# FFN down-projection: loading of the residual in single rows, and the moment at which finished partial sums are gathered between steps

A Trainium2 kernel in Tile, reviewed for correctness before it was run.

## The reference

~~~python
import numpy as np
import jax
import jax.numpy as jnp
from jax import lax
D_MODEL = 2048
BATCH = 1
SEQ = 512
DEPTH = 1
MEM_LEN = 256
EPS = 1e-6
NEG = -1e30
BIG = 1e30
NSA_HEADS = 8
NSA_KV_HEADS = 2
NSA_GROUP = NSA_HEADS // NSA_KV_HEADS
NSA_DK = 128
NSA_DV = 128
CMP_LEN = 32
CMP_STRIDE = 16
CMP_HIDDEN = 256
SEL_BLOCK = 64
SEL_TOP = 16
WINDOW = 512
NSA_QBLOCK = 64
GLA_HEADS = 4
GLA_DK = 128
GLA_DV = 256
GLA_GATE_RANK = 16
GLA_GATE_NORM = 16.0
GLA_CHUNK = 64
D_MIX = NSA_HEADS * NSA_DV + GLA_HEADS * GLA_DV
MEM_HEADS = 4
MEM_DH = 128
D_FF = -(-8 * D_MODEL // (3 * 256)) * 256
IN_SIZES = (
    NSA_HEADS * NSA_DK,
    NSA_KV_HEADS * NSA_DK, NSA_KV_HEADS * NSA_DV,
    NSA_KV_HEADS * NSA_DK, NSA_KV_HEADS * NSA_DV,
    NSA_KV_HEADS * NSA_DK, NSA_KV_HEADS * NSA_DV,
    3 * NSA_HEADS,
    GLA_HEADS * GLA_DK, GLA_HEADS * GLA_DK,
    GLA_HEADS * GLA_DV,
    GLA_GATE_RANK,
    GLA_HEADS * GLA_DV,
)
D_IN = sum(IN_SIZES)
kernel_name = 'hymba_nsa_gla_alibi_memory_block'
def rms_norm(u, g):
    uf = u.astype(jnp.float32)
    y = uf * lax.rsqrt(jnp.mean(uf * uf, axis=-1, keepdims=True) + EPS)
    return (y * g.astype(jnp.float32)).astype(u.dtype)
def alibi_slopes(n):
    return jnp.exp2(-8.0 * jnp.arange(1, n + 1, dtype=jnp.float32) / n)
def split_points():
    return np.cumsum(np.array(IN_SIZES))[:-1].tolist()
def nsa_mixer(q, k_cmp, v_cmp, k_slc, v_slc, k_win, v_win, gates,
              g_q, g_kc, g_ks, g_kw, pe_k, pe_v, w_ck1, w_ck2, w_cv1, w_cv2):
    f32 = jnp.float32
    B, T = q.shape[0], q.shape[1]
    HKV, G, QB = NSA_KV_HEADS, NSA_GROUP, NSA_QBLOCK
    n_cmp = (T - CMP_LEN) // CMP_STRIDE + 1
    n_sel = T // SEL_BLOCK
    n_top = min(SEL_TOP, n_sel)
    n_qb = T // QB
    ratio = SEL_BLOCK // CMP_STRIDE
    lead = CMP_LEN // CMP_STRIDE - 1
    tok = jnp.arange(n_cmp)[:, None] * CMP_STRIDE + jnp.arange(CMP_LEN)[None, :]
    def compress(u, pe, w1, w2):
        blk = u[:, tok] + pe[None, None, :, None, :]
        blk = blk.transpose(0, 1, 3, 2, 4).reshape(B, n_cmp, HKV, -1)
        return (jax.nn.silu(blk @ w1) @ w2).transpose(0, 2, 1, 3)
    kc = rms_norm(compress(k_cmp, pe_k, w_ck1, w_ck2), g_kc)
    vc = compress(v_cmp, pe_v, w_cv1, w_cv2)
    cmp_end = jnp.arange(n_cmp) * CMP_STRIDE + (CMP_LEN - 1)
    cmp_mid = jnp.arange(n_cmp).astype(f32) * CMP_STRIDE + 0.5 * (CMP_LEN - 1)
    r = np.arange(ratio + lead)
    st = CMP_STRIDE * (r - lead)
    ov = jnp.asarray((np.minimum(st + CMP_LEN, SEL_BLOCK) - np.maximum(st, 0)) / CMP_STRIDE, f32)
    sel_idx = jnp.arange(n_sel)[:, None] * ratio + jnp.asarray(r)[None, :]
    ksb = rms_norm(k_slc, g_ks).reshape(B, n_sel, SEL_BLOCK, HKV, NSA_DK).transpose(0, 3, 1, 2, 4)
    vsb = v_slc.reshape(B, n_sel, SEL_BLOCK, HKV, NSA_DV).transpose(0, 3, 1, 2, 4)
    pad_t = ((0, 0), (0, 0), (WINDOW, 0), (0, 0))
    kwp = jnp.pad(rms_norm(k_win, g_kw).transpose(0, 2, 1, 3), pad_t)
    vwp = jnp.pad(v_win.transpose(0, 2, 1, 3), pad_t)
    slopes = alibi_slopes(NSA_HEADS).reshape(HKV, G)
    sl5 = slopes[None, :, :, None, None]
    sl6 = slopes[None, :, :, None, None, None]
    jb = jnp.arange(n_sel)
    bi = jnp.arange(B)[:, None, None, None]
    hi = jnp.arange(HKV)[None, :, None, None]
    qn = rms_norm(q, g_q) * (NSA_DK ** -0.5)
    qs = qn.reshape(B, n_qb, QB, HKV, G, NSA_DK).transpose(1, 0, 3, 4, 2, 5)
    gs = gates.reshape(B, n_qb, QB, HKV, G, 3).transpose(1, 0, 3, 4, 2, 5)
    def block(args):
        c, qb, gb = args
        t = c * QB + jnp.arange(QB)
        s = jnp.einsum('bkgtd,bknd->bkgtn', qb, kc).astype(f32)
        vis = t[:, None] >= cmp_end[None, :]
        s = jnp.where(vis, s - sl5 * (t[:, None].astype(f32) - cmp_mid[None, :]), NEG)
        p = jax.nn.softmax(s, axis=-1)
        p = jnp.where(jnp.any(vis, axis=-1)[:, None], p, 0.0)
        o_cmp = jnp.einsum('bkgtn,bknd->bkgtd', p.astype(vc.dtype), vc)
        imp = jnp.pad(p.sum(2), ((0, 0), (0, 0), (0, 0), (lead, lead)))
        imp = jnp.einsum('bktjr,r->bktj', imp[..., sel_idx], ov)
        cur = (t // SEL_BLOCK)[:, None]
        forced = (jb == 0) | (jb == cur) | (jb == cur - 1)
        score = jnp.where(forced, BIG, jnp.where(jb <= cur, imp, NEG))
        top_s, top_i = lax.top_k(score, n_top)
        ks_g = ksb[bi, hi, top_i]
        vs_g = vsb[bi, hi, top_i]
        pos = top_i[..., None] * SEL_BLOCK + jnp.arange(SEL_BLOCK)
        tt = t[:, None, None]
        ok = (top_s > 0.5 * NEG)[..., None] & (pos <= tt)
        s = jnp.einsum('bkgtd,bktnsd->bkgtns', qb, ks_g).astype(f32)
        s = jnp.where(ok[:, :, None], s - sl6 * (tt - pos).astype(f32)[:, :, None], NEG)
        p = jax.nn.softmax(s.reshape(s.shape[:4] + (-1,)), axis=-1).reshape(s.shape)
        o_slc = jnp.einsum('bkgtns,bktnsd->bkgtd', p.astype(vs_g.dtype), vs_g)
        kw = lax.dynamic_slice_in_dim(kwp, c * QB, QB + WINDOW, axis=2)
        vw = lax.dynamic_slice_in_dim(vwp, c * QB, QB + WINDOW, axis=2)
        pos_w = c * QB - WINDOW + jnp.arange(QB + WINDOW)
        dw = t[:, None] - pos_w[None, :]
        okw = (dw >= 0) & (dw < WINDOW) & (pos_w >= 0)[None, :]
        s = jnp.einsum('bkgtd,bksd->bkgts', qb, kw).astype(f32)
        s = jnp.where(okw, s - sl5 * dw.astype(f32), NEG)
        p = jax.nn.softmax(s, axis=-1)
        o_win = jnp.einsum('bkgts,bksd->bkgtd', p.astype(vw.dtype), vw)
        return gb[..., 0:1] * o_cmp + gb[..., 1:2] * o_slc + gb[..., 2:3] * o_win
    out = lax.map(block, (jnp.arange(n_qb), qs, gs))
    return out.transpose(1, 0, 4, 2, 3, 5).reshape(B, T, NSA_HEADS, NSA_DV)
def gla_mixer(q, k, v, log_a):
    B, T, H, DK = q.shape
    DV = v.shape[-1]
    C = GLA_CHUNK
    n = T // C
    def chunks(u):
        return u.astype(jnp.float32).reshape(B, n, C, H, -1).transpose(1, 0, 3, 2, 4)
    causal = jnp.tril(jnp.ones((C, C), bool))[:, :, None]
    def step(S, inp):
        qc, kc, vc, ac = inp
        b = jnp.cumsum(ac, axis=2)
        decay = jnp.exp(jnp.where(causal, b[:, :, :, None, :] - b[:, :, None, :, :], -jnp.inf))
        attn = jnp.einsum('bhid,bhjd,bhijd->bhij', qc, kc, decay)
        o = (jnp.einsum('bhij,bhjv->bhiv', attn, vc)
             + jnp.einsum('bhid,bhdv->bhiv', qc * jnp.exp(b), S))
        b_end = b[:, :, -1:, :]
        S = (S * jnp.exp(b_end[:, :, 0, :, None])
             + jnp.einsum('bhjd,bhjv->bhdv', kc * jnp.exp(b_end - b), vc))
        return S, o
    S0 = jnp.zeros((B, H, DK, DV), jnp.float32)
    _, o = lax.scan(step, S0, (chunks(q), chunks(k), chunks(v), chunks(log_a)))
    return o.transpose(1, 0, 3, 2, 4).reshape(B, T, H, DV)
def hybrid_layer(x, mem, g_mix, w_in, b_nsa_gate, g_q, g_kc, g_ks, g_kw, pe_k, pe_v,
                 w_ck1, w_ck2, w_cv1, w_cv2, g_nsa_out, w_gk2, b_gk, g_gla_out, w_out,
                 g_cross, g_mem, w_cq, w_ck, w_cv, g_cq, g_ck, w_co, g_ffn, w_gu, w_down):
    B, T, _ = x.shape
    M = mem.shape[1]
    h = rms_norm(x, g_mix)
    (q, k_c, v_c, k_s, v_s, k_w, v_w, g_logit,
     q_l, k_l, v_l, a_l, r_l) = jnp.split(h @ w_in, split_points(), axis=-1)
    def heads(u, nh):
        return u.reshape(B, T, nh, -1)
    hkv = NSA_KV_HEADS
    gates = jax.nn.sigmoid(g_logit + b_nsa_gate).reshape(B, T, NSA_HEADS, 3)
    o_nsa = nsa_mixer(heads(q, NSA_HEADS), heads(k_c, hkv), heads(v_c, hkv), heads(k_s, hkv),
                      heads(v_s, hkv), heads(k_w, hkv), heads(v_w, hkv), gates,
                      g_q, g_kc, g_ks, g_kw, pe_k, pe_v, w_ck1, w_ck2, w_cv1, w_cv2)
    o_nsa = rms_norm(o_nsa, g_nsa_out).reshape(B, T, -1)
    log_a = jax.nn.log_sigmoid((a_l @ w_gk2 + b_gk).astype(jnp.float32)) / GLA_GATE_NORM
    o_gla = gla_mixer(heads(q_l, GLA_HEADS) * (GLA_DK ** -0.5), heads(k_l, GLA_HEADS),
                      heads(v_l, GLA_HEADS), heads(log_a, GLA_HEADS))
    o_gla = rms_norm(o_gla, g_gla_out).astype(x.dtype).reshape(B, T, -1) * jax.nn.silu(r_l)
    x = x + jnp.concatenate([o_nsa, o_gla], axis=-1) @ w_out
    hq = rms_norm(x, g_cross)
    hm = rms_norm(mem, g_mem)
    cq = rms_norm((hq @ w_cq).reshape(B, T, MEM_HEADS, MEM_DH), g_cq) * (MEM_DH ** -0.5)
    ck = rms_norm((hm @ w_ck).reshape(B, M, MEM_HEADS, MEM_DH), g_ck)
    cv = (hm @ w_cv).reshape(B, M, MEM_HEADS, MEM_DH)
    s = jnp.einsum('bthd,bmhd->bhtm', cq, ck).astype(jnp.float32)
    p = jax.nn.softmax(s, axis=-1).astype(cv.dtype)
    x = x + jnp.einsum('bhtm,bmhd->bthd', p, cv).reshape(B, T, -1) @ w_co
    hf = rms_norm(x, g_ffn)
    gg, uu = jnp.split(hf @ w_gu, 2, axis=-1)
    return x + (jax.nn.silu(gg) * uu) @ w_down
def setup_inputs(seed: int = 0) -> dict:
    key = jax.random.key(seed)
    keys = iter(jax.random.split(key, 40))
    L = DEPTH
    def nrm(shape, scale):
        return scale * jax.random.normal(next(keys), shape, jnp.float32)
    def gain(n):
        return 1.0 + nrm((L, n), 0.05)
    return {
        'x': nrm((BATCH, SEQ, D_MODEL), 1.0),
        'mem': nrm((BATCH, MEM_LEN, D_MODEL), 1.0),
        'g_mix': gain(D_MODEL),
        'w_in': nrm((L, D_MODEL, D_IN), D_MODEL ** -0.5),
        'b_nsa_gate': nrm((L, 3 * NSA_HEADS), 0.1),
        'g_q': gain(NSA_DK),
        'g_kc': gain(NSA_DK),
        'g_ks': gain(NSA_DK),
        'g_kw': gain(NSA_DK),
        'pe_k': nrm((L, CMP_LEN, NSA_DK), 0.5),
        'pe_v': nrm((L, CMP_LEN, NSA_DV), 0.5),
        'w_ck1': nrm((L, CMP_LEN * NSA_DK, CMP_HIDDEN), (CMP_LEN * NSA_DK) ** -0.5),
        'w_ck2': nrm((L, CMP_HIDDEN, NSA_DK), CMP_HIDDEN ** -0.5),
        'w_cv1': nrm((L, CMP_LEN * NSA_DV, CMP_HIDDEN), (CMP_LEN * NSA_DV) ** -0.5),
        'w_cv2': nrm((L, CMP_HIDDEN, NSA_DV), CMP_HIDDEN ** -0.5),
        'g_nsa_out': gain(NSA_DV),
        'w_gk2': nrm((L, GLA_GATE_RANK, GLA_HEADS * GLA_DK), GLA_GATE_RANK ** -0.5),
        'b_gk': nrm((L, GLA_HEADS * GLA_DK), 0.1),
        'g_gla_out': gain(GLA_DV),
        'w_out': nrm((L, D_MIX, D_MODEL), D_MIX ** -0.5),
        'g_cross': gain(D_MODEL),
        'g_mem': gain(D_MODEL),
        'w_cq': nrm((L, D_MODEL, MEM_HEADS * MEM_DH), D_MODEL ** -0.5),
        'w_ck': nrm((L, D_MODEL, MEM_HEADS * MEM_DH), D_MODEL ** -0.5),
        'w_cv': nrm((L, D_MODEL, MEM_HEADS * MEM_DH), D_MODEL ** -0.5),
        'g_cq': gain(MEM_DH),
        'g_ck': gain(MEM_DH),
        'w_co': nrm((L, MEM_HEADS * MEM_DH, D_MODEL), (MEM_HEADS * MEM_DH) ** -0.5),
        'g_ffn': gain(D_MODEL),
        'w_gu': nrm((L, D_MODEL, 2 * D_FF), D_MODEL ** -0.5),
        'w_down': nrm((L, D_FF, D_MODEL), D_FF ** -0.5),
    }
def reference(x, mem, g_mix, w_in, b_nsa_gate, g_q, g_kc, g_ks, g_kw, pe_k, pe_v,
              w_ck1, w_ck2, w_cv1, w_cv2, g_nsa_out, w_gk2, b_gk, g_gla_out, w_out,
              g_cross, g_mem, w_cq, w_ck, w_cv, g_cq, g_ck, w_co, g_ffn, w_gu, w_down):
    for l in range(DEPTH):
        x = hybrid_layer(x, mem, g_mix[l], w_in[l], b_nsa_gate[l], g_q[l], g_kc[l], g_ks[l],
                         g_kw[l], pe_k[l], pe_v[l], w_ck1[l], w_ck2[l], w_cv1[l], w_cv2[l],
                         g_nsa_out[l], w_gk2[l], b_gk[l], g_gla_out[l], w_out[l],
                         g_cross[l], g_mem[l], w_cq[l], w_ck[l], w_cv[l], g_cq[l], g_ck[l],
                         w_co[l], g_ffn[l], w_gu[l], w_down[l])
    return x
_drawn_inputs = setup_inputs
def setup_inputs(seed=0):
    import zlib
    import numpy as np
    out = dict(_drawn_inputs(seed))
    spreads = {}
    factors = {'b_nsa_gate': 3.769,
     'g_q': 2.798,
     'g_kc': 7.227,
     'g_ks': 4.789,
     'g_kw': 4.935,
     'b_gk': 3.853,
     'g_gla_out': 3.239,
     'g_cross': 8.0,
     'g_mem': 8.0,
     'g_cq': 8.0,
     'g_ck': 8.0,
     'g_ffn': 8.0}
    for name, (base, spread) in spreads.items():
        noise = np.random.default_rng([zlib.crc32(name.encode()), seed]).standard_normal(out[name].shape)
        drawn = base * np.exp(spread * noise) if base else spread * noise
        out[name] = jnp.asarray(drawn.astype(out[name].dtype))
    for name, factor in factors.items():
        out[name] = (out[name] * factor).astype(out[name].dtype)
    return out
~~~

## The kernel before

This version passed the check below.

Parts that the change does not touch are left out, as marked.

~~~python
import math
from contextlib import ExitStack
import numpy as np
import concourse.bass as bass
import concourse.tile as tile
from concourse import mybir
from concourse._compat import with_exitstack
F32 = mybir.dt.float32
F32R = mybir.dt.float32r
U32 = mybir.dt.uint32
AF = mybir.ActivationFunctionType
OP = mybir.AluOpType
AX = mybir.AxisListType
T = 512
D = 2048
KT = D // 128
MEM = 256
NT = T // 128
D_FF = 5632
NF = D_FF // 128
KP = KT // 2
NB = D_FF // 512
AHEAD = 150
EVICT = 170
NK = NF // 2
NH = 8
GH = 4
GATE_NORM = 16.0
EPS = 1e-6
HEAD_SCALE = 128.0 ** -0.5
LEVELS = (64, 32, 16, 8, 4, 2, 1)
UM = {s: 128 + 64 * n for n, s in enumerate(LEVELS)}
POFF = (0, 128, 384, 768)
PTB = 1
MIX_ORDER = (0, 1, 4, 5, 2, 3, 8, 9, 10, 11, 12, 6, 13, 14, 15, 7)
IN_ORDER = (1, 2, 8, 3, 9, 4, 10, 5, 11, 6, 12, 7, 13)
TOFF = (0, 512, 896, 1152)
W_SUM, W_NORM, W_LEVEL = 3, 2, 2
FIRST_SUM, LAST_SUM = 70, 576
X_AT = ("KV", (3, 12, 14, 7, 15, 13, 2, 1, 0, 8)), ("KS", (11, 4, 5, 6)), ("q1", (9,)), ("on", (10,))
OC = "M", "M", "on", "KV"
SV = {}
# ... lines 43 to 48 left out
NSV = _n
@with_exitstack
def hybrid_block(ctx: ExitStack, tc: tile.TileContext, x_t, mem_t, sv, cmat, umask, w_a, w_r67, w_v, w_vg, w_v3,
                 w_vsw, w_gk2, w_c1, w_c2, w_out, w_cq, w_ck, w_cv, w_co, w_gu, w_down, y_t):
    nc = tc.nc
    V, S, G, PE = nc.vector, nc.scalar, nc.gpsimd, nc.tensor
    const = ctx.enter_context(tc.tile_pool(name="const", bufs=1))
    held = ExitStack()
    pool_b = held.enter_context(tc.tile_pool(name="sbb", bufs=1))
    first = ExitStack()
    pool = first.enter_context(tc.tile_pool(name="sba", bufs=1, side="right"))
    LATE = {"X", "P", "PH", "PL", "Q", "n", "e", "st", "ss", "sm", "mn", "cf"}
    dram = ctx.enter_context(tc.tile_pool(name="dram", bufs=8, space=bass.MemoryType.DRAM))
    psp = ctx.enter_context(tc.tile_pool(name="ps", bufs=1, space=bass.MemoryType.PSUM))
    def sb(shape, tag, bufs, dt=F32):
        return (pool_b if tag in LATE else pool).tile(shape, dt, name=tag, tag=tag, bufs=bufs)
# ... lines 65 to 70 left out
    ones_r = pool.tile([128, 128], F32R, name="ones_r")
    for tag, bufs in (("KV", 12), ("on", 3), ("q1", 2), ("rs", 1)):
        sb([128, 512], tag, bufs)
    cm = pool.tile([128, 640], F32, name="cm")
    vc = pool.tile([96, 256], F32R, name="vc")
# ... lines 76 to 78 left out
    def bank(tag):
        return psp.tile([128, 512], F32, name=tag, tag=tag, bufs={"mm": 3, "s": 2, "t": 2, "o": 1}[tag])
    BUFS = {"X": 32, "KV": 12, "M": 4, "Q": 4, "st": 6, "e": 2, "q1": 2, "n": 3, "on": 3, "rs": 1, "ss": 1}
# ... lines 82 to 84 left out
    def mm(*args, **kw):
        last_mm[0] = PE.matmul(*args, **kw)
    class Flows:
        def __init__(self):
# ... lines 89 to 98 left out
        def tick(self):
            self.now += 1
            while self.marks and self.marks[0][0] <= self.now:
                self.marks.pop(0)[1]()
            for f in list(self.live):
# ... lines 104 to 111 left out
    td = [dram.tile([128, 2048], F32, name="td", tag="td", bufs=NK) for kp in range(NK)]
    def add_quarters(j, accumulate):
        dst = [td[i % NK][:, 1024 * (i // NK):1024 * (i // NK) + 1024] for i in (j, j - NK)]
        def go():
# ... lines 116 to 119 left out
            tc.add_manual_dep(i.ins, last_mm[0].ins.name,
# ... lines 121 to 123 left out
    gu0 = [dram.tile([128, 2048], F32, name="gu0", tag="gu0", bufs=KP) for kp in range(KP)]
    def add_block(kp, k):
        d = gu0[kp]
        def go():
# ... lines 128 to 133 left out
            tc.add_manual_dep(i.ins, last_mm[0].ins.name,
# ... lines 135 to 153 left out
    class Weights:
# ... lines 155 to 160 left out
        def load(self):
# ... lines 162 to 168 left out
            for b in range(0, n, self.step):
                c = slice(b, min(b + self.step, n))
                nc.sync.dma_start(raw[:, c], self.src[:, a + c.start:a + c.stop])
                split(hi[:, c], lo[:, c], raw[:, c])
            self.parts.append((hi, lo))
# ... lines 174 to 185 left out
    held_vecs = const.tile([128, 192], F32, name="vecs")
    vecs = held_vecs[:, :NSV]
    ident = const.tile([128, 128], F32, name="ident")
    gates = pool.tile([128, NT, 24], F32, name="gates")
    fold = pool.tile([128, 64], F32, name="fold")
    nc.sync.dma_start(vecs, sv)
    S.preload_act_table_set("natural_log_exp_and_others")
    dist, cdist = cm[:, 0:512], cm[:, 512:640]
# ... lines 194 to 197 left out
    ones = pool.tile([128, 64], F32, name="ones")
# ... lines 199 to 212 left out
    def column_sums(sq, cols=T, tag="n", ps="s", wait=1):
# ... lines 214 to 216 left out
        ps = bank(ps)[:, :cols]
        mm(ps, ones_r, hi, start=True, stop=False)
        mm(ps, ones_r, lo, start=False, stop=True)
        return ps
    def token_norm(ss, n, cols=T):
# ... lines 222 to 225 left out
    def token_norm_col(ss, n, tiles, more=None):
        ps = bank("s")
        for i in range(tiles):
            mm(ps[:, i:i + 1], ss[:, 128 * i:128 * i + 128], one, start=True, stop=more is None)
            if more is not None:
                mm(ps[:, i:i + 1], more[:, 128 * i:128 * i + 128], one, start=False, stop=True)
        rc = const.tile([128, 8], F32, name="rc", tag="rc", bufs=4)[:, :tiles]
        inv_rms(rc, ps[:, :tiles], n, const.tile([128, 32], F32, name="rt", tag="rt", bufs=1)[:, :tiles])
# ... lines 234 to 259 left out
    def natural(src, lhs, cols, n, before=None, after=None, tags=("mm", "mm", "o", "mm"), each=1):
        banks_ = [bank(tags[i]) for i in range(n // each)]
        acc = [banks_[i // each][:, cols * (i % each):cols * (i % each) + 512 // each] for i in range(n)]
        for kq in range(4):
# ... lines 264 to 266 left out
            for k in range(4):
                kt = 4 * kq + k
                for i in range(n):
                    mm3(acc[i][:, :cols], lhs(kt, i), w(cols * k, cols), start=kt == 0 and i % each == 0,
                        stop=kt == KT - 1 and i % each == each - 1)
                    if i % 2:
                        flows.tick()
# ... lines 274 to 288 left out
    def load_mem(kt):
        t = row("st")
        nc.sync.dma_start(t, mem_t[:, MEM * kt:MEM * kt + 512])
        pair = row("X", F32R), row("X", F32R)
        for k in range(2):
# ... lines 294 to 322 left out
    def keep(t, tag, bufs):
        d = dram.tile([128, 512], F32, name=tag, tag=tag, bufs=bufs)
        G.dma_start(d, t)
        return d
    def spill(t):
        d = dram.tile([128, 512], F32, name="spill")
# ... lines 329 to 349 left out
    for kq in range(4):
# ... lines 351 to 356 left out
        for k in range(4):
# ... lines 358 to 361 left out
            for h in range(4):
                mm3(acc_k[h // 2][:, MEM * (h % 2):MEM * (h % 2) + MEM], wk(512 * k + 128 * h, 128), mg[kt],
                    start=kt == 0 and h % 2 == 0, stop=kt == KT - 1 and h % 2 == 1)
            flows.tick()
        mem_after(kq)
    flows.start(mem_values(acc_v))
    for a in range(2):
        flows.start(mem_keys(a, acc_k[a]))
    nc.sync.dma_start(ident, cmat[:, 0:128])
    nc.sync.dma_start(cm, cmat[:, 128:768])
    xg = []
    ss = row("ss")
    def load_x(kt):
        xr = row("st")
        with tc.high_priority(offset=100):
            nc.sync.dma_start(xr, x_t[:, kt, :])
        xg.append(split_row(xr, vec("g_mix", kt)))
        if kt == 0:
# ... lines 380 to 404 left out
    for i in range(2):
        nc.sync.dma_start(um[i], umask[:, 512 * i:512 * i + 512])
    nc.sync.dma_start(gkr, w_gk2)
    def in_tile(n):
        return project(Weights(w_a[n], 2048), xg)
    def gate_logits(acc):
# ... lines 411 to 429 left out
        for i in range(NT):
            PE.transpose(pg[:96, 128 * i:128 * i + 128], al[:, i, :96], ident)
        S.copy(ga, pg[:96])
        V.tensor_sub(ga[32:64], pg[32:64], ga[32:64])
# ... lines 434 to 439 left out
    vl.append(v23)
    V.tensor_add(fold, ident[:, :64], ident[:, 64:])
    mix = [None] * KT
    glas = []
    def gla_head(h, qk):
# ... lines 445 to 447 left out
        pz = bank("s")
        mm(pz, gk2[:, 128 * h:128 * h + 128], ga, start=True, stop=True)
        b = vec("b_gk", h)
        t1 = row("n")
# ... lines 452 to 483 left out
        for j in range(NT):
            b = slice(128 * j, 128 * j + 128)
            mm(ps[:, b], k[:, b], q[:, b], start=True, stop=True)
        place(0, ps)
        def level(s, ex):
# ... lines 489 to 493 left out
        def prepare(s):
# ... lines 495 to 499 left out
            if s > 64:
# ... lines 501 to 508 left out
                if s == 128:
                    V.tensor_add(e128, ev[:, :, 0], ev[:, :, 1])
            elif s < 64:
                c3 = c.rearrange("p (n s) -> p n s", s=2 * s)
                V.tensor_sub(ex.rearrange("p (n s) -> p n s", s=2 * s), c3,
# ... lines 514 to 519 left out
        def products(s, qk):
            ps = bank("s")
            if s == 256:
                mm(ps[:, 0:256], qk[:, 0:128], qk[:, 256:512], start=True, stop=True)
                mm(ps[:, 256:512], qk[:, 128:256], qk[:, 256:512], start=True, stop=True)
                V.tensor_copy(at[:, 640:1152], ps)
            elif s == 128:
                mm(ps[:, 0:128], qk[:, 0:128], qk[:, 128:256], start=True, stop=True)
                mm(ps[:, 128:256], qk[:, 256:384], qk[:, 384:512], start=True, stop=True)
                V.tensor_copy(at[:, 512:640], ps[:, 0:128])
                V.tensor_copy(at[:, 1152:1280], ps[:, 128:256])
            else:
                for j in range(NT):
                    blk = qk[:, 128 * j:128 * j + 128]
                    mm(ps[:, 64 * j:64 * j + 64], blk, blk.rearrange("p (n t s) -> p n t s", t=2, s=s)[:, :, 1],
                       start=True, stop=True)
                place(s, ps)
        before = None
# ... lines 538 to 594 left out
    def compress_unit(acc, which, lu, halves):
        w = Weights(w_c1[which, lu], 2048)
        for l in range(8):
# ... lines 598 to 600 left out
            high = (acc[:64, :256], halves[l // 4][:, c:c + 64], lo)
            first, last = lu == 0 and l == 0, lu == 3 and l == 7
            for i, m in enumerate((both, high) if first else (high, both)):
                mm(*m, start=first and i == 0, stop=last and i == 1)
            if l % 4 == 3:
                flows.tick()
    def compress_end(acc):
# ... lines 608 to 610 left out
        pre = acc[:64, 256:]
        mm(pre, fold, a, start=True, stop=True)
        h1 = row("q1")[:64, :256]
        S.activation(h1, pre, AF.Exp, scale=-1.0)
# ... lines 615 to 619 left out
        for m in range(2):
            PE.transpose(pt[:, 64 * m:64 * m + 64], h1[:, 128 * m:128 * m + 128], ident[:64, :64])
        ht = sb([128, 2, 64], "ht", 1)
        V.tensor_copy(ht, pt[:, :128].rearrange("p (m n) -> p m n", n=64))
# ... lines 624 to 633 left out
    c2 = row("st").rearrange("p (a m d) -> p a m d", a=2, m=2)
    nc.sync.dma_start(c2, w_c2)
    keys = [[None, None], [None, None]]
    done = set()
# ... lines 638 to 678 left out
    def nsa_head(h, ps):
# ... lines 680 to 687 left out
        for i in range(NT):
            mm(pn[:, i:i + 1], sq[:, 128 * i:128 * i + 128], one, start=True, stop=True)
        qs = triple("qs")
        sc, sl, neg = qs[:, 0], qs[:, 1], qs[:, 2]
# ... lines 692 to 697 left out
        yield W_NORM
        while not {"kc", ("k", 0, kv), ("k", 1, kv)} <= done or h and ("s", h - 1) not in done:
            yield 1
        sm = triple("sm")
# ... lines 702 to 725 left out
        for b in range(2):
            p = sb([128, 1280], "P", 2)
            ps_.append(p)
            for i in range(NT):
# ... lines 730 to 733 left out
                q = part(qn, 128 * i, 128)
                c = 32 if b == 0 and i < 3 else 0
                mm3(s[:, :c + n], q, part(keys[b][kv], 0 if b or c else 32, c + n), start=True, stop=True)
                if c and i == 0:
                    mm3(s[:, 160:192], part(qn, 384, 128), part(keys[0][kv], 0, 32), start=True, stop=True)
                    visible(3, s[:, 160:192])
                if c:
# ... lines 741 to 750 left out
        done.add(("s", h))
        while "vc" not in done or h and ("a", h - 1) not in done:
            yield 1
        pct = bank("t")
        for i in range(NT):
            PE.transpose(pct[:96, 128 * i:128 * i + 128], pc3[:, i].rearrange("p r n -> p (r n)"), ident)
        pcs = row("e", F32R)[:96]
        S.copy(pcs, pct[:96])
        V.tensor_sub(pcs[64:], pct[64:96], pcs[64:])
        o = None
        for b in range(2):
            pt = sb([128, 1280], "PH", PTB, F32R), sb([128, 1280], "PL", PTB, F32R)
            def turn(j):
                n = 128 * (NT - j)
                tp = bank("t")
                for i in range(j, NT):
                    PE.transpose(tp[:, 128 * (i - j):128 * (i - j) + 128],
                                 ps_[b][:, POFF[i] + 128 * j:POFF[i] + 128 * j + 128], ident)
                split(*part(pt, TOFF[j], n), tp[:, :n])
            def weigh(j):
                n = 128 * (NT - j)
                mm3(o[:, 128 * j:], part(vsw[j], 256 * b + 128 * kv, 128), part(pt, TOFF[j], n),
                    start=False, stop=b == 1 and j == NT - 1)
            turn(0)
            yield 2
            if b == 0:
                o = bank("o")
                mm(o, vc[:, 128 * kv:128 * kv + 128], pcs, start=True, stop=False)
            for j in range(1, NT):
                turn(j)
# ... lines 781 to 834 left out
    for tag, ms in X_AT:
        for m in ms:
            xs[m] = wide()[:, :T] if tag == "KS" else row(tag)
            nc.sync.dma_start(xs[m], x_t[:, m, :])
    ss = row("ss")
    x1g = []
# ... lines 841 to 861 left out
    def cross_norm(ss):
        yield 1
        r = token_norm_col(ss, D, NT)
        r2 = const.tile([128, 8], F32, name="rc", tag="rc", bufs=4)[:, :4]
        V.tensor_mul(r2, r, r)
        rc.extend((r, r2))
    def cross_head(h, ps):
# ... lines 869 to 874 left out
        for i in range(NT):
            mm(pn[:, i:i + 1], sq[:, 128 * i:128 * i + 128], one, start=True, stop=True)
        cf = triple("cf")
        sc, tmp, v = cf[:, 0], cf[:, 1], cf[:, 2]
# ... lines 879 to 883 left out
        for a in range(2):
            yield 1
            s = bank("s")
            for i in range(2):
                mm3(s[:, MEM * i:MEM * i + MEM], part(q, 128 * (2 * a + i), 128), part(ckp, MEM * h, MEM),
                    start=True, stop=True)
            p = row("e")
            two = slice(2 * a, 2 * a + 2)
            V.tensor_reduce(mn[:, 0, two], s.rearrange("p (i n) -> p i n", i=2), axis=AX.X, op=OP.max, negate=True)
            V.tensor_mul(mn[:, 0, two], mn[:, 0, two], sc[:, two])
            for i in range(2):
# ... lines 895 to 905 left out
        for b in range(2):
            tp = bank("t")
            for i in range(NT):
                c = MEM * (i % 2) + 128 * b
                PE.transpose(tp[:, 128 * i:128 * i + 128], halves[i // 2][:, c:c + 128], ident)
            pt = sb([128, 1280], ("PH", "PL")[b], PTB)[:, :512]
            (S.copy if b else V.tensor_copy)(pt, tp)
# ... lines 913 to 935 left out
    held.close()
    BUFS2 = {"T2": 8, "raw": 3, "qh": 5, "ql": 4, "PA": 16, "PB": 17, "C": 8, "pad": 1}
    COLS2 = {"raw": 2048, "qh": 1024, "ql": 1024, "PB": 1280, "pad": 24}
    pools2 = {}
    def open_pool(names, **side):
        p = ctx.enter_context(tc.tile_pool(name="s" + names[0], bufs=1, reuse_waits="tile", **side))
        for n in names:
            pools2[n] = p
            sb2(n)
    def sb2(tag, dt=F32):
        return pools2[tag].tile([128, COLS2.get(tag, 512)], dt, name=tag, tag=tag, bufs=BUFS2[tag])
    sb1 = sb2
    def split_cols(raw, a, n):
        hi, lo = sb1("qh", F32R), sb1("ql", F32R)
        split(hi[:, :n], lo[:, :n], raw[:, a:a + n])
        return hi, lo
    open_pool(("PA", "PB"))
    for m in range(4):
        co_part(ps4[m], m, (3,))
    ssd = [dram.tile([128, 512], F32, name="ss", tag="ss", bufs=2) for _ in range(2)]
    combos, x2d = [], []
    def begin_combos(m, x):
        if m % 2 == 0:
            combos.append(sb2("PB"))
        both = combos[-1]
        S.activation(both[:, 512 * (m % 2):512 * (m % 2) + 512], x, AF.Copy, scale=vec("g_ffn", m))
        if m % 2:
            first = sb2("PA", F32R), sb2("PA", F32R)
            combos[-1] = [first, None, both]
            q = both[:, :1024].rearrange("p (a c) -> p a c", a=2)[:, :, :256]
            split(*[t.rearrange("p (a c) -> p a c", a=2) for t in first], q)
    def sums(kp):
        def go():
# ... lines 969 to 973 left out
            V.tensor_sub(b0, a0, b0)
            rest = sb2("PB", F32R), sb2("PB", F32R)
            combos[kp][1] = rest
            split(*rest, t)
        return go
    def factor(kp, a, i):
        return part(combos[kp][a > 1], 256 * (0, 1, 3, 4, 0, 1, 2)[a] + 128 * i, 128)
    def product(banks, kp, a, w, start, stop, again):
        for i in range(2):
            mm3(banks[i], factor(kp, a, i), w, start=start, stop=stop, again=again)
    def weights_a(kp):
        with tc.high_priority(offset=60):
            raw = sb([128, 1024], "w", 4)
            nc.sync.dma_start(raw[:, 0:512], w_gu[0, kp, :, 1536:2048])
            nc.sync.dma_start(raw[:, 512:1024], w_gu[0, kp, :, 0:512])
            hi, lo = sb([128, 1024], "wh", 3, F32R), sb([128, 1024], "wl", 3, F32R)
            split(hi, lo, raw)
# ... lines 991 to 993 left out
    def unsummed(kp):
        for banks, a in ((b1, 0), (bp, 1)):
            product(banks, kp, a, wa[kp][a], kp == 0, kp == KP - 1, False)
    def square(m):
        sq = xs[m - 2] if m > 1 else row(("rs", "q1")[m])
# ... lines 999 to 1003 left out
    for m in range(KT):
# ... lines 1005 to 1011 left out
        if m % 4 == 0:
            x2d.append(dram.tile([128, 2048], F32, name="x2", tag="x2", bufs=4))
        S.dma_start(x2d[-1][:, 512 * (m % 4):512 * (m % 4) + 512], x)
        if m % 2 and m < 13:
            co.append(Weights(w_co[m // 2 + 2], 1024, ahead=60))
        begin_combos(m, x)
# ... lines 1018 to 1029 left out
    def weights_1(n, kp):
        raw = sb1("raw")
        nc.sync.dma_start(raw[:, :1536], w_gu[n, kp, :, 512:2048])
        V.tensor_add(raw[:, 0:1024], raw[:, 0:1024], raw[:, 512:1536])
        a = split_cols(raw, 0, 1024)
        V.tensor_add(raw[:, 1536:2048], raw[:, 0:512], raw[:, 1024:1536])
        kept[kp] = sb1("T2")
        S.copy(kept[kp], raw[:, 1536:2048])
        b = split_cols(raw, 1024, 1024)
        return part(b, 512, 512), part(b, 0, 512), part(a, 0, 512), part(a, 512, 512)
    def weights_2(n, kp):
        raw = sb1("raw")
        nc.sync.dma_start(raw[:, :1024], w_gu[n, kp, :, 0:1024])
        V.tensor_add(raw[:, 1024:1536], raw[:, 0:512], kept[kp])
        a = split_cols(raw, 0, 1024)
        b = split_cols(raw, 1024, 512)
        return part(a, 0, 512), part(b, 0, 512), part(a, 512, 512)
    def weights_b(kp):
        raw = sb1("raw")
        nc.sync.dma_start(raw[:, :1536], gu0[kp][:, 512:2048])
        a = split_cols(raw, 0, 1024)
        b = split_cols(raw, 1024, 512)
        return part(b, 0, 512), part(a, 0, 512), part(a, 512, 512)
    def weights_c(kp):
        raw = sb1("raw")
        nc.sync.dma_start(raw[:, 0:512], gu0[kp][:, 0:512])
        nc.sync.dma_start(raw[:, 512:1024], w_gu[0, kp, :, 512:1024])
        a = split_cols(raw, 0, 1024)
        return part(a, 0, 512), part(a, 512, 512)
    PHASE_1 = (4, 0, 5, 3)
    PHASE_2 = (1, 2, 6)
    def phase(load, banks, plan, middle, last, fresh, ahead, extra, fence=(), by_pair=False):
        ws = {}
        def weights(kp):
# ... lines 1064 to 1071 left out
        for p, kp in sorted(head, key=lambda h: h[1]) if by_pair else head:
            product(banks[p], kp, plan[p], ws[kp][p], fresh and kp == 0, False, not fresh)
        for kp in range(2, KP):
            weights(kp)
            for p in last if kp == KP - 1 else middle:
                product(banks[p], kp, plan[p], ws[kp][p], False, kp == KP - 1, not fresh)
            for go in extra.get(kp, ()):
                go()
    GRP = [range(g, min(g + 2, NB)) for g in range(0, NB, 2)]
    hd = [dram.tile([128, 7 * 512 * len(g)], F32, name="h", tag=f"h{g[0]}", bufs=1) for g in GRP]
    def turn(hs, n, k, tag="s"):
        def go():
            ps = [bank(tag), bank(tag)]
            for f in range(2):
                c = 256 * k + 128 * f
                for i in range(NT):
                    PE.transpose(ps[f][:, 128 * i:128 * i + 128], hs[i][:, c:c + 128], ident)
            e, o, a, b = [sb1("T2") for _ in range(4)]
            S.copy(e, ps[0])
            S.copy(o, ps[1])
# ... lines 1092 to 1104 left out
    def norm_2():
        nonlocal rc2
        ss = [sb2("C") for _ in range(2)]
        for t, d in zip(ss, ssd):
            G.dma_start(t, d)
        with tc.issue_after(last_mm[0].ins):
            rc2 = token_norm_col(ss[0], D, NT, ss[1])
        n2 = const.tile([128, 8], F32, name="rc", tag="rc", bufs=4)[:, :NT]
# ... lines 1113 to 1115 left out
    for n in range(NB):
        if n == 0:
            u, c11 = [sb2("C") for _ in range(2)], [sb2("C") for _ in range(2)]
            with tc.high_priority(offset=2 * EVICT):
                for i in range(2):
# ... lines 1121 to 1123 left out
            bu, b2, b3 = [bank("mm"), bank("mm")], [bank("mm"), bank("o")], [bank("t"), bank("t")]
            phase(weights_b, (bu, b2, b3), (4, 5, 3), (1, 2, 0), (0, 1, 2), True, AHEAD, {KP - 3: [norm_2]}, (fa, fv),
                  True)
        else:
            b1 = c11 = [bank("mm"), bank("mm")]
            bu = [bank("s"), bank("s")]
            b2 = [bank("t"), bank("t")]
            b3 = [bank("mm"), bank("o")]
            phase(lambda kp: weights_1(n, kp), (bu, b1, b2, b3), PHASE_1, (2, 3, 1, 0), (1, 0, 2, 3), True, AHEAD, {},
                  fence)
            u = [sb2("C") for _ in range(2)]
        c22 = [sb2("C") for _ in range(2)]
        with tc.high_priority(offset=EVICT):
            for i in range(2):
                if n:
                    fa = S.copy(u[i], b1[i])
                V.tensor_sub(u[i], u[i], bu[i])
            for i in range(2):
                V.tensor_add(c22[i], u[i], b2[i])
            for i in range(2):
                fv = V.tensor_add(c22[i], c22[i], b3[i])
        extra = {}
        if hs:
            extra = {2: [turn(hs, n - 1, 0)], 4: [turn(hs, n - 1, 1)]}
        if n == 0:
            phase(weights_c, (b2, b3), (2, 6), (0, 1), (0, 1), False, AHEAD, {}, (fv,))
        else:
            phase(lambda kp: weights_2(n, kp), (b1, b2, b3), PHASE_2, (1, 0, 2), (0, 1, 2), False, AHEAD, extra,
                  (fa, fv))
        g1, g2 = [sb2("C") for _ in range(2)], [sb2("C") for _ in range(2)]
        with tc.high_priority(offset=EVICT):
            for i in range(2):
                fa = S.activation(g1[i], c11[i], AF.Silu, scale=rc2[0][:, i:i + 1])
            for i in range(2):
                V.tensor_add(g2[i], u[i], b2[i])
            for i in range(2):
                fv = V.tensor_add(u[i], u[i], b3[i])
        fence = fa, fv
        for i in range(2):
            S.activation(g2[i], g2[i], AF.Silu, scale=rc2[0][:, 2 + i:3 + i])
        for i in range(2):
            V.scalar_tensor_tensor(g1[i], u[i], rc2[1][:, i:i + 1], g1[i], op0=OP.mult, op1=OP.mult)
        for i in range(2):
            V.scalar_tensor_tensor(g2[i], c22[i], rc2[1][:, 2 + i:3 + i], g2[i], op0=OP.mult, op1=OP.mult)
        hs = g1 + g2
    STEPS = ((6,), (0, 3), (4, 5), (1, 2))
    quad = [(i, j) for i in range(2) for j in range(2)]
    groups, dw = {}, {}
    def load_h(step, g):
        for a in STEPS[step]:
            n = 512 * len(GRP[g])
            raw = sb2("PB")
            nc.sync.dma_start(raw[:, :n], hd[g][:, a * n:a * n + n])
            hi, lo = sb2("PB", F32R), sb2("PB", F32R)
            split(hi[:, :n], lo[:, :n], raw[:, :n])
            groups[a, g] = hi, lo
    def load_w(step, kp):
        with tc.high_priority(offset=AHEAD):
            raw = sb1("raw")
            x, y = raw[:, :1024], raw[:, 1024:]
            if step == 0:
                nc.sync.dma_start(x, w_down[3, kp])
                nc.sync.dma_start(y, w_down[3, kp + 1])
            elif step == 1:
                nc.sync.dma_start(x, w_down[0, kp])
                nc.sync.dma_start(y, w_down[1, kp])
            elif step == 2:
                nc.sync.dma_start(raw, td[kp])
                x, y = y, x
            else:
                nc.sync.dma_start(x, w_down[2, kp])
                nc.sync.dma_start(y, td[kp][:, 1024:])
            w = [split_cols(raw, 0, 1024)]
            if step % 2:
                V.tensor_add(y, x, y)
            w.append(split_cols(raw, 1024, 1024))
            if step == 2:
                w.reverse()
            if step == 0:
                dw[0, kp], dw[0, kp + 1] = w[:1], w[1:]
            else:
                dw[step, kp] = w
    def down_product(step, r, kp, which):
        a, c = STEPS[step][r], 256 * (kp % 4)
        fresh = (step, r) != (2, 0)
        for x in which:
            i, j = quad[x]
            mm3(banks[r][x], part(groups[a, kp // 4], c + 128 * i, 128), part(dw[step, kp][r], 512 * j, 512),
                start=fresh and kp == 0, stop=kp == NK - 1, again=not fresh)
    res = {}
    def turn_x2(m, raw):
        b, j = m // 8, m % 8 // 4
        if m % 8 == 0:
            res[1, b] = [sb1("T2") for _ in range(4)]
            if b:
                res[0, b] = [sb2("C") for _ in range(4)]
            else:
                res[0, b] = [sb2("PA") for _ in range(4)]
        ps = bank("t")
        for i in range(NT):
            c = 512 * (m % 4) + 128 * i
            PE.transpose(ps[:, 128 * i:128 * i + 128], raw[:, c:c + 128], ident)
        for i in range(NT):
            S.copy(res[i // 2, b][2 * (i % 2) + j][:, 128 * (m % 4):128 * (m % 4) + 128], ps[:, 128 * i:128 * i + 128])
    def store(x, a, b):
        i, j = quad[x]
        c = 1024 * b + 512 * j
        nc.sync.dma_start(y_t[2 * a + i, :, c:c + 512], res[a, b][x])
    def gather(op, a, b, src, x, last=False):
        op(res[a, b][x], res[a, b][x], src[x])
        if last:
            store(x, a, b)
    def gather_all(*steps):
        for s in steps:
            for x in range(4):
                gather(*s[:4], x, *s[4:])
    ADD, SUB = V.tensor_add, V.tensor_sub
    SETS = ("mm", "o", "t", "t"), ("s", "s", "mm", "mm")
    banks = [None, [bank(t) for t in SETS[1]]]
    for g in range(len(GRP) - 1):
        load_h(0, g)
    for step, plan in enumerate(STEPS):
        rs_ = range(len(plan))
        if step == 0:
            banks[0] = banks[1]
        elif step == 1:
            banks = [[bank(t) for t in SETS[r]] for r in rs_]
        elif step == 2:
            banks[1] = [bank(t) for t in SETS[1]]
        else:
            banks = [[bank(t) for t in SETS[r]] for r in rs_]
        for kp in range(NK):
            if step or kp % 2 == 0:
                load_w(step, kp)
            if kp in (1, NK - 1):
                for r in rs_ if kp == 1 else reversed(rs_):
                    for x in range(4):
                        for k in (kp - 1, kp):
                            down_product(step, r, k, (x,))
                        if step == 3 and kp == NK - 1:
                            gather(ADD, *((0, 0), (1, 0))[r], banks[r], x, True)
            elif 1 < kp < NK - 2:
                for r in rs_:
                    down_product(step, r, kp, range(4))
            if step == 0 and kp % 2 and 5 <= kp < 21:
                for m in (kp - 5, kp - 4):
                    if m % 4 == 0:
                        raw = sb1("raw")
                        nc.sync.dma_start(raw, x2d[m // 4])
                    turn_x2(m, raw)
            if step == 0 and kp in (2, 4):
                turn(hs, NB - 1, kp // 2 - 1, "t")()
            if step == 0 and kp == 11:
                load_h(0, len(GRP) - 1)
            if step < 3 and kp % 4 == 3:
                load_h(step + 1, kp // 4)
        if step < 3:
            load_h(step + 1, len(GRP) - 1)
        if step == 0:
            gather_all((ADD, 0, 1, banks[0]))
        elif step == 1:
            gather_all((ADD, 0, 0, banks[0]), (ADD, 0, 1, banks[1]), (ADD, 1, 1, banks[1]))
        elif step == 2:
            u = [sb2("C") for x in range(4)]
            for x in range(4):
                S.copy(u[x], banks[0][x])
            gather_all((SUB, 1, 1, banks[1]), (ADD, 1, 0, banks[1]),
                       (SUB, 1, 1, u, True), (SUB, 0, 1, u, True), (ADD, 1, 0, u))
_OUT = (4, 128, 2048)
def _a_tiles(w):
    k, n = w.shape
    return np.ascontiguousarray(w.reshape(k // 128, 128, n // 128, 128).transpose(2, 1, 0, 3)).reshape(
        n // 128, 128, k)
def _b_group(w):
    return np.ascontiguousarray(w.reshape(4, 4, 128, w.shape[1]).transpose(0, 2, 1, 3)).reshape(4, 128, -1)
def _constants():
    f = np.float32
    p = np.arange(128)
    cm = np.zeros((128, 768), f)
    cm[:, 0:128] = np.eye(128, dtype=f)
    d = p[:, None] + 384 - np.arange(512)[None, :]
    cm[:, 128:640] = np.where(d >= 0, d, 1e33)
    t = p[:, None, None] + 128 * np.arange(4)[None, :, None]
    n = np.arange(32)[None, None, :]
    cd = np.where((t >= 16 * n + 31) & (n < 31), t - (16 * n + 15.5), 1e33)
    cm[:, 640:768] = cd.reshape(128, 128)
    j, i = p[:, None], p[None, :]
    um = np.zeros((128, 1024), np.uint32)
    um[:, :128] = j == i
    for s in LEVELS:
        late = p[p % (2 * s) >= s][None, :]
        um[:, UM[s]:UM[s] + 64] = (j // (2 * s) == late // (2 * s)) & (j % (2 * s) < s)
    return cm, um
def _pack(inputs):
    a = {k: np.asarray(v) for k, v in inputs.items()}
    f = np.float32
    w_in = a["w_in"][0]
    cols = {}
    o = 0
    for name, n in (("q", 1024), ("k_c", 256), ("v_c", 256), ("k_s", 256), ("v_s", 256), ("k_w", 256), ("v_w", 256),
                    ("g", 24), ("q_l", 512), ("k_l", 512), ("v_l", 1024), ("a_l", 16), ("r_l", 1024)):
        cols[name] = w_in[:, o:o + n]
        o += n
    tiles = []
    for h in range(GH):
        tiles += [cols["q_l"][:, 128 * h:128 * h + 128], cols["k_l"][:, 128 * h:128 * h + 128]]
    for name in ("k_c", "v_c", "k_s", "k_w", "q"):
        tiles.append(cols[name])
    tiles.append(cols["r_l"][:, :768])
    w_a = _a_tiles(np.concatenate(tiles, axis=1))
    v_l = cols["v_l"]
    w_vg = _b_group(np.concatenate([cols["a_l"], cols["g"], v_l[:, 512:768]], axis=1))
    w_gk2 = np.zeros((3, 32, 512), f)
    w_gk2[:, :16] = a["w_gk2"]
    def col(v):
        return v.reshape(-1, 128).T
    sv = np.zeros((128, NSV), f)
    def put(name, v):
        s = SV[name]
        sv[:, s[0]:s[1]] = v
    for name in ("g_mix", "g_cross", "g_mem", "g_ffn", "g_q", "g_kc", "g_ks", "g_kw", "b_gk", "g_cq", "g_ck"):
        put(name, col(a[name][0]))
    put("g_nsa", col(a["g_nsa_out"][0]))
    put("g_gla", col(a["g_gla_out"][0]))
    put("b_gate", a["b_nsa_gate"])
    put("pe_k", a["pe_k"][0].T)
    put("pe_v", a["pe_v"][0].T)
    put("eps", 1e-6)
    put("one", 1.0)
    put("valid", (np.arange(128)[:, None] + 128 * np.arange(4)[None, :] >= 31).astype(f))
    def c1(w):
        return np.ascontiguousarray(w.reshape(4, 8, 128, 256).transpose(0, 2, 1, 3)).reshape(4, 128, 2048)
    def c2(w):
        return w.reshape(2, 128, 128).transpose(1, 0, 2)
    gu = a["w_gu"][0]
    g4 = gu.reshape(KP, 2, 128, 2, NB, 512)
    wgu = np.ascontiguousarray(np.stack([g4[:, 1, :, 0], g4[:, 1, :, 1], g4[:, 0, :, 1], g4[:, 0, :, 0]], axis=2)
                               .transpose(3, 0, 1, 2, 4)).reshape(NB, KP, 128, 2048)
    dn = a["w_down"][0]
    wdn = np.ascontiguousarray(dn.reshape(NK, 2, 128, 2, 1024).transpose(1, 3, 0, 2, 4)).reshape(4, NK, 128, 1024)
    cm, um = _constants()
    return {
        "x_t": np.ascontiguousarray(a["x"][0].T.reshape(KT, 128, T).transpose(1, 0, 2)),
        "mem_t": np.ascontiguousarray(a["mem"][0].T.reshape(KT, 128, MEM).transpose(1, 0, 2)).reshape(128, KT * MEM),
        "sv": sv, "cmat": cm, "umask": um, "w_a": w_a, "w_r67": np.ascontiguousarray(cols["r_l"][:, 768:].reshape(KT, 128, 256).transpose(1, 0, 2)).reshape(128, -1),
        "w_v": _b_group(v_l[:, :512]), "w_vg": w_vg,
        "w_v3": _b_group(v_l[:, 768:]), "w_vsw": _b_group(np.concatenate([cols["v_s"], cols["v_w"]], axis=1)),
        "w_gk2": w_gk2.reshape(96, 512),
        "w_c1": np.stack([c1(a["w_ck1"][0]), c1(a["w_cv1"][0])]),
        "w_c2": np.ascontiguousarray(np.stack([c2(a["w_ck2"][0]), c2(a["w_cv2"][0])], axis=1)),
        "w_out": _a_tiles(a["w_out"][0].reshape(KT, 128, D)[list(MIX_ORDER)].reshape(D, D)), "w_cq": _a_tiles(a["w_cq"][0]), "w_ck": _b_group(a["w_ck"][0]),
        "w_cv": _b_group(a["w_cv"][0]), "w_co": np.ascontiguousarray(_a_tiles(a["w_co"][0]).reshape(8, 2, 128, 512).transpose(0, 2, 1, 3))
        .reshape(8, 128, 1024), "w_gu": wgu, "w_down": wdn,
    }
def kernel(**inputs):
# ... lines 1379 to 1382 left out
    args = [nc.dram_tensor(k, v.shape, mybir.dt.from_np(v.dtype), kind="ExternalInput").ap()
            for k, v in arrays.items()]
    args.append(nc.dram_tensor("out_0_dram", _OUT, F32, kind="ExternalOutput").ap())
# ... lines 1386 to 1390 left out
~~~

## The change

The down-projection no longer borrows the large `raw` staging slots for the residual. Each of the sixteen rows of `x2d` is fetched into its own `PA` slot, five trips ahead of the transposes that use it, so `raw` serves only weights. The gathers that fold a finished step's PSUM banks into `res` are put in a `pending` list and issued at `kp == 1` of the next step, behind the splits of that step's first two weight tiles. TensorE should then find its first operands ready sooner at each step boundary.

~~~diff
--- before.py
+++ after.py
@@ -1210,9 +1210,9 @@
             i, j = quad[x]
             mm3(banks[r][x], part(groups[a, kp // 4], c + 128 * i, 128), part(dw[step, kp][r], 512 * j, 512),
                 start=fresh and kp == 0, stop=kp == NK - 1, again=not fresh)
     res = {}
-    def turn_x2(m, raw):
+    def turn_x2(m):
         b, j = m // 8, m % 8 // 4
         if m % 8 == 0:
             res[1, b] = [sb1("T2") for _ in range(4)]
             if b:
@@ -1220,10 +1220,9 @@
             else:
                 res[0, b] = [sb2("PA") for _ in range(4)]
         ps = bank("t")
         for i in range(NT):
-            c = 512 * (m % 4) + 128 * i
-            PE.transpose(ps[:, 128 * i:128 * i + 128], raw[:, c:c + 128], ident)
+            PE.transpose(ps[:, 128 * i:128 * i + 128], x2p[m][:, 128 * i:128 * i + 128], ident)
         for i in range(NT):
             S.copy(res[i // 2, b][2 * (i % 2) + j][:, 128 * (m % 4):128 * (m % 4) + 128], ps[:, 128 * i:128 * i + 128])
     def store(x, a, b):
         i, j = quad[x]
@@ -1241,21 +1240,27 @@
     SETS = ("mm", "o", "t", "t"), ("s", "s", "mm", "mm")
     banks = [None, [bank(t) for t in SETS[1]]]
     for g in range(len(GRP) - 1):
         load_h(0, g)
+    pending = []
+    x2p = {}
+    def load_x2(m):
+        x2p[m] = sb2("PA")
+        nc.sync.dma_start(x2p[m], x2d[m // 4][:, 512 * (m % 4):512 * (m % 4) + 512])
     for step, plan in enumerate(STEPS):
         rs_ = range(len(plan))
-        if step == 0:
-            banks[0] = banks[1]
-        elif step == 1:
-            banks = [[bank(t) for t in SETS[r]] for r in rs_]
-        elif step == 2:
-            banks[1] = [bank(t) for t in SETS[1]]
-        else:
-            banks = [[bank(t) for t in SETS[r]] for r in rs_]
         for kp in range(NK):
             if step or kp % 2 == 0:
                 load_w(step, kp)
+            if kp == 1:
+                for s in pending:
+                    gather_all(s)
+                if step == 0:
+                    banks[0] = banks[1]
+                elif step == 2:
+                    banks[1] = [bank(t) for t in SETS[1]]
+                else:
+                    banks = [[bank(t) for t in SETS[r]] for r in rs_]
             if kp in (1, NK - 1):
                 for r in rs_ if kp == 1 else reversed(rs_):
                     for x in range(4):
                         for k in (kp - 1, kp):
@@ -1266,12 +1271,12 @@
                 for r in rs_:
                     down_product(step, r, kp, range(4))
             if step == 0 and kp % 2 and 5 <= kp < 21:
                 for m in (kp - 5, kp - 4):
-                    if m % 4 == 0:
-                        raw = sb1("raw")
-                        nc.sync.dma_start(raw, x2d[m // 4])
-                    turn_x2(m, raw)
+                    turn_x2(m)
+            if step == 0 and kp % 2 == 0 and kp < 16:
+                for m in (kp, kp + 1):
+                    load_x2(m)
             if step == 0 and kp in (2, 4):
                 turn(hs, NB - 1, kp // 2 - 1, "t")()
             if step == 0 and kp == 11:
                 load_h(0, len(GRP) - 1)
@@ -1279,17 +1284,17 @@
                 load_h(step + 1, kp // 4)
         if step < 3:
             load_h(step + 1, len(GRP) - 1)
         if step == 0:
-            gather_all((ADD, 0, 1, banks[0]))
+            pending = [(ADD, 0, 1, banks[0])]
         elif step == 1:
-            gather_all((ADD, 0, 0, banks[0]), (ADD, 0, 1, banks[1]), (ADD, 1, 1, banks[1]))
+            pending = [(ADD, 0, 0, banks[0]), (ADD, 0, 1, banks[1]), (ADD, 1, 1, banks[1])]
         elif step == 2:
             u = [sb2("C") for x in range(4)]
             for x in range(4):
                 S.copy(u[x], banks[0][x])
-            gather_all((SUB, 1, 1, banks[1]), (ADD, 1, 0, banks[1]),
-                       (SUB, 1, 1, u, True), (SUB, 0, 1, u, True), (ADD, 1, 0, u))
+            pending = [(SUB, 1, 1, banks[1]), (ADD, 1, 0, banks[1]),
+                       (SUB, 1, 1, u, True), (SUB, 0, 1, u, True), (ADD, 1, 0, u)]
 _OUT = (4, 128, 2048)
 def _a_tiles(w):
     k, n = w.shape
     return np.ascontiguousarray(w.reshape(k // 128, 128, n // 128, 128).transpose(2, 1, 0, 3)).reshape(
~~~

## The check

The check is the build for the chip, then a run in the instruction-level simulator with its race detector on. The run must end, and the outputs must be finite and agree with the reference within bounds. The ways it can end:

A. it passes
B. a data race: two accesses to the same memory (SBUF, PSUM or DRAM) that nothing orders, a PSUM bank conflict among them
C. a semaphore race: a wait that different increments can meet, or an increment or clear that is not ordered with a wait and can change what the wait sees
D. deadlock or hang: instructions wait on each other for ever, whether the build finds the cycle, the simulator stops, or the run times out
E. NaN or inf turns up in an output or on the way
F. wrong values: finite, but they differ from the reference by more than the check allows
G. a read of memory that was never written or still holds another tile's data, or an access out of bounds
H. the build refuses the kernel: no space, an operand or instruction that the hardware rules do not allow, or a check of the builder such as low-precision accumulation
I. the chip stops the program with an error

## The review, before the run

**`PA` slots (least trusted).** `PA` has 16 slots, and the FFN fills all of them with the `first` pairs of `combos` (8 pairs of 2). Those are read only through factors 0 and 1. Their last reader is `PHASE_2` of the last `n`, earlier in the code than any `load_x2`.

The down phase now writes 20 `PA` tiles: 16 `x2p` and four of `res[0, 0]`, which live to the end. The order of first writes is:
- `x2p` 0–5 at `kp` 0, 2, 4 (6 tiles).
- `res[0,0][0]` and `[2]` at `kp` 5 (8 tiles).
- `x2p` 6–9 at `kp` 6 and 8 (12 tiles).
- `res[0,0][1]` and `[3]` at `kp` 9, where `m = 4` gives `j = 1` (14 tiles).
- `x2p` 10 and 11 at `kp` 10 (16 tiles).

The seventeenth is `x2p[12]` at `kp` 12. By then `turn_x2` has consumed rows 0–7 (`kp` 5, 7, 9, 11), so eight slots are releasable. No tile waits on a reader that comes later in the code.

**Load against use.** `kp % 2 == 0 and kp < 16` loads `m = kp, kp + 1`, covering 0–15. The odd trips 5–19 turn `kp - 5, kp - 4`, also 0–15. Row `m` is always loaded five trips (`m` even) before its turn, so there is no missing key and no unwritten read. The DMA-to-TensorE dependency and the slot reuse are on tracked tiles.

**Layout.** The old transpose read `raw` at `512 * (m % 4) + 128 * i`. The new DMA takes columns `512 * (m % 4)` onward of `x2d[m // 4]`, and the transpose reads `128 * i`. The data are the same, fp32, and the tile is exactly 512 columns wide. The DRAM slice matches the slice written by `S.dma_start(x2d[-1][...], x)`.

**Deferred gathers.** Each `pending` tuple captures its list, of banks or `u`, before `banks` is rebound. At `kp == 1` the gathers come before the rebinding and before any product of the new step, because `kp = 0` issues no product.
- Step 0: `pending` is empty, and `banks[0] = banks[1]` runs before the first product.
- Step 1: the gather reads step 0's s, s, mm, mm; the new set needs 1 + 2 mm banks and two s, whose first writes follow.
- Step 2: `banks[0]` is kept, and factor 4 accumulates onto product 0 with `fresh` false. `(ADD, 0, 0, banks[0])` must see product 0 alone. It still precedes `down_product(2, 0, ...)` in the code, so the write-after-read dependency holds TensorE back.
- Step 3: `u` was copied at the end of step 2. The gathers run in the old order with `True` on the same entries, and the final adds at `kp == NK - 1` come later. Each `res` quarter is stored once, after its last update.

`gather_all(s)` passes one tuple through `*steps`, so the unpacking is right. `pending` is replaced after steps 0–2, and each list runs exactly once.

**PSUM accumulation.** The Trainium skill's "PSUM — Partial Sum Buffer" page says a matmul without `first_mm` adds where the written bit is set. `banks[0]` is not started afresh between steps 1 and 2, and the gather only reads it, so this is unchanged.

**Other slots.** Two `load_w` calls now precede the gathers; they hold 4 `qh` of 5 and 4 `ql` of 4, as before. All readers of the previous step's splits are earlier in the code. `raw` loses a user. `C` holds four of `res[0, 1]` plus four `u`, which is 8 of 8. `T2` holds 8 of 8 in `res`. Both are as before.

**Engine order.** Nothing in the two `load_w` calls depends on the gathers, and the gathers do not depend on those loads. Putting one after the other on VectorE makes no cycle.

**Semaphores and numerics.** No semaphore is written by hand. The adds and subtracts keep their order, so rounding should be the same.

The remaining doubt is the `PA` pool's `reuse_waits="tile"` with DMA now a writer of that tag. `PB` in the same pool already takes DMA writes in `load_h`.

A 91%, B 2%, C 0.5%, D 2.5%, E 0.5%, F 1%, G 1%, H 1%, I 0.5%

Forecast: A

## The result

The version passed the check. It also gave the right result on a Trainium2 chip.

## An earlier try

An earlier version of this change deadlocked:

~~~text
DeadlockException: Deadlock detected!
Tile t_16986 (needed by I-16987, InstMatmult from kernel.py::1225) is waiting for a slot of tag 't' (without tag= or offset=, a tile's tag is its name) of pool 'ps' (bufs=2); all of that tag's slots are held by t_16738, t_16739.
Tile raw_17894 (needed by I-17895, InstDMACopy from kernel.py::1191) is waiting for a slot of tag 'raw' (without tag= or offset=, a tile's tag is its name) of pool 'sT2' (bufs=3); all of that tag's slots are held by raw_16976, raw_17178, raw_17860.
Tile qh_17866 (needed by I-17868, InstTensorCopy from kernel.py::145) is waiting for a slot of tag 'qh' (without tag= or offset=, a tile's tag is its name) of pool 'sT2' (bufs=5); all of that tag's slots are held by qh_17706, qh_17716, qh_17786, qh_17820, qh_17862.
Tile ql_17863 (needed by I-17865, InstTensorTensor from kernel.py::146) is waiting for a slot of tag 'ql' (without tag= or offset=, a tile's tag is its name) of pool 'sT2' (bufs=4); all of that tag's slots are held by ql_17707, ql_17717, ql_17787, ql_17821.
[cut]
~~~

From that version to this one:

~~~diff
--- before.py
+++ after.py
@@ -1205,30 +1205,29 @@
                 dw[step, kp] = w
     def down_product(step, r, kp, which):
         a, c = STEPS[step][r], 256 * (kp % 4)
         fresh = (step, r) != (2, 0)
         for x in which:
             i, j = quad[x]
             mm3(banks[r][x], part(groups[a, kp // 4], c + 128 * i, 128), part(dw[step, kp][r], 512 * j, 512),
                 start=fresh and kp == 0, stop=kp == NK - 1, again=not fresh)
     res = {}
-    def turn_x2(m, raw):
+    def turn_x2(m):
         b, j = m // 8, m % 8 // 4
         if m % 8 == 0:
             res[1, b] = [sb1("T2") for _ in range(4)]
             if b:
                 res[0, b] = [sb2("C") for _ in range(4)]
             else:
                 res[0, b] = [sb2("PA") for _ in range(4)]
         ps = bank("t")
         for i in range(NT):
-            c = 512 * (m % 4) + 128 * i
-            PE.transpose(ps[:, 128 * i:128 * i + 128], raw[:, c:c + 128], ident)
+            PE.transpose(ps[:, 128 * i:128 * i + 128], x2p[m][:, 128 * i:128 * i + 128], ident)
         for i in range(NT):
             S.copy(res[i // 2, b][2 * (i % 2) + j][:, 128 * (m % 4):128 * (m % 4) + 128], ps[:, 128 * i:128 * i + 128])
     def store(x, a, b):
         i, j = quad[x]
         c = 1024 * b + 512 * j
         nc.sync.dma_start(y_t[2 * a + i, :, c:c + 512], res[a, b][x])
     def gather(op, a, b, src, x, last=False):
         op(res[a, b][x], res[a, b][x], src[x])
         if last:
@@ -1237,49 +1236,52 @@
         for s in steps:
             for x in range(4):
                 gather(*s[:4], x, *s[4:])
     ADD, SUB = V.tensor_add, V.tensor_sub
     SETS = ("mm", "o", "t", "t"), ("s", "s", "mm", "mm")
     banks = [None, [bank(t) for t in SETS[1]]]
     for g in range(len(GRP) - 1):
         load_h(0, g)
     pending = []
+    x2p = {}
+    def load_x2(m):
+        x2p[m] = sb2("PA")
+        nc.sync.dma_start(x2p[m], x2d[m // 4][:, 512 * (m % 4):512 * (m % 4) + 512])
     for step, plan in enumerate(STEPS):
         rs_ = range(len(plan))
-        if step == 0:
-            banks[0] = banks[1]
-        elif step == 1:
-            banks = [[bank(t) for t in SETS[r]] for r in rs_]
-        elif step == 2:
-            banks[1] = [bank(t) for t in SETS[1]]
-        else:
-            banks = [[bank(t) for t in SETS[r]] for r in rs_]
         for kp in range(NK):
             if step or kp % 2 == 0:
                 load_w(step, kp)
+            if kp == 1:
+                for s in pending:
+                    gather_all(s)
+                if step == 0:
+                    banks[0] = banks[1]
+                elif step == 2:
+                    banks[1] = [bank(t) for t in SETS[1]]
+                else:
+                    banks = [[bank(t) for t in SETS[r]] for r in rs_]
             if kp in (1, NK - 1):
-                while pending:
-                    gather_all(pending.pop(0))
                 for r in rs_ if kp == 1 else reversed(rs_):
                     for x in range(4):
                         for k in (kp - 1, kp):
                             down_product(step, r, k, (x,))
                         if step == 3 and kp == NK - 1:
                             gather(ADD, *((0, 0), (1, 0))[r], banks[r], x, True)
             elif 1 < kp < NK - 2:
                 for r in rs_:
                     down_product(step, r, kp, range(4))
-            if step < 2 and kp % 2 and 5 <= kp < 13:
-                for m in (kp + 3 - 8 * step, kp + 4 - 8 * step):
-                    if m % 4 == 0:
-                        raw = sb1("raw")
-                        nc.sync.dma_start(raw, x2d[m // 4])
-                    turn_x2(m, raw)
+            if step == 0 and kp % 2 and 5 <= kp < 21:
+                for m in (kp - 5, kp - 4):
+                    turn_x2(m)
+            if step == 0 and kp % 2 == 0 and kp < 16:
+                for m in (kp, kp + 1):
+                    load_x2(m)
             if step == 0 and kp in (2, 4):
                 turn(hs, NB - 1, kp // 2 - 1, "t")()
             if step == 0 and kp == 11:
                 load_h(0, len(GRP) - 1)
             if step < 3 and kp % 4 == 3:
                 load_h(step + 1, kp // 4)
         if step < 3:
             load_h(step + 1, len(GRP) - 1)
         if step == 0:
~~~

## Why

The earlier try shows which resource was tight: the two `t` banks.

**The waiter.** In that version line 1225 is the transpose in `turn_x2`. The failing numbers match the start of a half of the rows: `raw_16976`, its DMA, four `T2` tiles, four more `res` tiles, then `t_16986`. So `m` is 0 or 8.

**The holder.** `t_16738` and `t_16739` fit `"mm", "o", "t", "t"` of step 1. Four more banks end at 16743. From there to the residual `raw`, the code gives:
- six `load_w` of 12 numbers: 72;
- the four gathers of step 0: 4;
- 16 `mm3` at `kp` 1 and 32 at `kp` 2 to 5, at three matmuls each: 144;
- `load_h(2, 0)` at `kp` 3: 12.

These add up to 232, and 16744 + 232 = 16976. The body of `mm3` is left out, so the three matmuls are an assumption, but the count closes exactly. The waiter is therefore `m = 0` at step 1, `kp` 5.

**The cycle.** In code order the `t` banks are written at `kp` 1 of step 1, the waiting transpose comes at `kp` 5, and the last readers of the banks come in step 2: `(ADD, 0, 0, banks[0])` and `S.copy(u[x], banks[0][x])`. The transpose needs a `t` slot. That slot is free only after the gather, which updates `res[0, 0]`, and `turn_x2` must fill `res[0, 0]` first. No order of the work breaks this. The `raw`, `qh` and `ql` waits carry higher numbers. One `raw` slot is held by the residual tile itself, and those waits can be consequences.

**Why this version holds.** `if step == 0 and kp % 2 and 5 <= kp < 21:` turns all sixteen rows in step 0. There `banks[0]` is made of `s`, `s`, `mm`, `mm`, so `t` serves only short-lived turns. Step 1 first writes its `t` banks afterwards. The kernel before had the same placement of turns and also passed.

**`PA`.** The seventeenth first write is `x2p[12]` at `kp` 12. The turns of rows 0 to 7 stand at `kp` 5, 7, 9 and 11, so their slots can be freed without any later code. Each row is loaded five trips before its turn.

**Deferred gathers.** `banks[0]` is kept from step 1 to step 2, where `fresh` is false for `r` 0. `(ADD, 0, 0, banks[0])` must read product 0 alone. It stands at `kp == 1` before the first product, since `kp` 0 issues none, and Tile keeps that write after the read. Placed after the products of that trip, it would read product 0 plus part of product 4, giving wrong values (not run). The tuples hold the old bank tiles or `u`, so rebinding `banks` does not redirect them.

**Not settled.** The last step changed three things together: the place of the turns, `raw` against `PA`, and the point where `banks` is bound. The cycle needs only the first to be broken. Whether deferred gathers with `raw` for the residual would build with all turns in step 0 was not run. No run shown gives a time, so the gain at step boundaries is not shown either.

## On a chip

The version also gave the right result on a Trainium2 chip. The Trainium skill's "PSUM — Partial Sum Buffer" page says the hardware does not arbitrate a collision on a shared PSUM bank but raises an error and can return wrong data. Nothing shown says how fast the new order runs there.

## The review in hindsight

The forecast was right. Two steps decided it. One was the `PA` count: the seventeenth tile is `x2p[12]` and its slot comes from rows already turned. The other was the remark that `(ADD, 0, 0, banks[0])` stands before the first product of step 2.

There is one real gap. The review counted `mm` and `s` for step 1 but never `t`, although `turn_x2` takes a `t` bank and step 1 holds both until the end of step 2. That was the resource on which the earlier try deadlocked. The line that closes it, `if step == 0 and kp % 2 and 5 <= kp < 21:`, was not quoted; its trips were used only for the `PA` count and for load against use. Its sentence "No tile waits on a reader that comes later in the code" was shown for `PA` alone; for `t` it holds because every turn lies in step 0.

The doubt was placed on `PA` and its `reuse_waits="tile"`, which caused no trouble.

## What to carry to other kernels

When work is moved between the steps of a kernel, list every slot it needs and who holds that tag in the new step, PSUM banks included. An accumulator kept across steps owns its banks until its last reader; a job placed in between that needs the same tag deadlocks if no other slot of the tag can come free and that reader also needs the job's result. When a read of an accumulator is deferred, check that it still comes before the first write that adds to it. In a deadlock report, counting tile numbers back through the code can name the loop trip of waiter and holder.
